# A change to a kernel

A Trainium2 kernel in raw Bass. Each change is traced through the code before it is run; then its result is given, and at the end why.

## The inputs

From the reference program:

~~~python
D_MODEL = 1024
BATCH = 1
SEQ = 256
DEPTH = 1
HEAD_DIM = 64
SCALE = HEAD_DIM ** -0.5
NEG_INF = -1e30
EPS = 1e-6
A_GROUPS = ((128, 1), (512, 4), (2048, 16))
A_HEADS_PER_GROUP = 4
A_HEADS = A_HEADS_PER_GROUP * len(A_GROUPS)
A_WIDTH = A_HEADS * HEAD_DIM
A_OUT = A_HEADS_PER_GROUP * HEAD_DIM
A_BLOCK = max(w // d for w, d in A_GROUPS)
LRU_WIDTH = D_MODEL // 2
LRU_BLOCKS = 8
LRU_BLOCK_DIM = LRU_WIDTH // LRU_BLOCKS
CONV_WIDTH = 4
LRU_C = 8.0
C_HEADS = 8
C_WIDTH = C_HEADS * HEAD_DIM
MOBA_BLOCK = 256
MOBA_TOPK = 3
MOBA_Q_CHUNK = 32
REL_BUCKETS = 32
REL_MAX_DIST = 2048
REL_HEADS = A_HEADS + C_HEADS
FFN_HIDDEN = -(-8 * D_MODEL // (3 * 256)) * 256
IN_SIZES = (A_WIDTH, A_WIDTH, A_WIDTH, LRU_WIDTH, LRU_WIDTH, C_WIDTH, C_WIDTH, C_WIDTH, 3 * D_MODEL)
IN_COLS = sum(IN_SIZES)
DEPTH_2 = 2
ROPE_THETA = 10000.0
Q_BLOCK = 128
A_HEADS_2 = 8
A_KV_HEADS = 2
A_WINDOW = 128
B_HEADS = 4
IDX_HEADS = 4
IDX_DIM = 64
IDX_TOPK_MAX = 256
C_HEADS_2 = 4
C_NOPE = 64
def setup_inputs(seed=0):
    out = dict(first_inputs(seed))
    for name, value in second_inputs(seed + 1).items():
        if name != "x":
            out[name + "_2"] = value
    return out
def setup_inputs(seed=0):
    import zlib
    import numpy as np
    out = dict(_drawn_inputs(seed))
    spreads = {}
    factors = {'lru_ba': 8.0,
     'lru_bx': 6.514,
     'attn_sinks_2': 5.63,
     'c_q_norm_g_2': 4.216,
     'c_kv_norm_g_2': 8.0}
    for name, (base, spread) in spreads.items():
        noise = np.random.default_rng([zlib.crc32(name.encode()), seed]).standard_normal(out[name].shape)
        drawn = base * np.exp(spread * noise) if base else spread * noise
        out[name] = jnp.asarray(drawn.astype(out[name].dtype))
    for name, factor in factors.items():
        out[name] = (out[name] * factor).astype(out[name].dtype)
    return out
~~~

## The kernel

This version passes the check below. Parts that the changes do not touch are left out, as marked.

~~~python
import math
from contextlib import ExitStack
import numpy as np
import concourse.bass as bass
from concourse import mybir
F32 = mybir.dt.float32
F32R = mybir.dt.float32r
ALU = mybir.AluOpType
ACT = mybir.ActivationFunctionType
AX = mybir.AxisListType
P = 128
S = 256
TT = S // P
D = 1024
KD = D // P
NEG = -1e30
SEL = -3e38
HD = 64
A_HEADS, A_GROUPS, A_PER = 12, 3, 4
C_HEADS = 8
# ... lines 21 to 39 left out
TW = 2048
COL_TILES = [0, 3, 6, 1, 4, 7, 2, 5, 8] + list(range(9, 31))
N_COL = len(COL_TILES)
G_LATE = 28
T_PA, T_PB, T_PC, T_WO = 31, 32, 34, 36
T_FFN = 40
FFN_E = FFN // 256
T_L = T_FFN + 3 * FFN_E
# ... lines 48 to 126 left out
                add(i % RAW, 4 if kind == "P" else 2, pair_at, pair_tile(l, kind, e, part))
            else:
                add(i % RAW, 1 if kind == "D" else 2, at, moe_tile(l, kind, e, part))
# ... lines 130 to 143 left out
L_COLS = [4, 5, 6, 7, 0, 1, 2, 3]
L_WIDTHS = [min(256, IN2 - tile * 256) for tile in L_COLS]
# ... lines 146 to 160 left out
SLOTS = 3 * P
# ... lines 162 to 204 left out
    def __init__(self, eng, sem, base=0, per=0, turn=0):
        self.eng, self.sem, self.base, self.per, self.turn, self.n = eng, sem, base, per, turn, 0
# ... lines 207 to 215 left out
def build(nc, I, out):
    with ExitStack() as ctx:
        def sb(name, shape, dt=F32):
            return ctx.enter_context(nc.sbuf_tensor(name, shape, dt))
        def sem(name):
            return ctx.enter_context(nc.semaphore(name))
        ps = ctx.enter_context(nc.psum_tensor("ps", [P, 8, 512], F32))
# ... lines 223 to 225 left out
        whi = sb("whi", [P, 3, TW], F32R)
        wlo = sb("wlo", [P, 3, TW], F32R)
        act_both = sb("act_both", [P, KD, 2, S], F32R)
        act_hi, act_lo = act_both[:, :, 0, :], act_both[:, :, 1, :]
# ... lines 230 to 233 left out
        x_tok = sb("x_tok", [P, TT, D])
# ... lines 235 to 241 left out
        moe_r = sb("moe_r", [P, arena_w], F32R)
        ident = cst[:, C_ID:C_ID + P]
# ... lines 244 to 307 left out
        xg_hi = moe_r[:, 0:KD * SLOTS].rearrange("p (k s) -> p k s", k=KD)
        xg_lo = moe_r[:, KD * SLOTS:2 * KD * SLOTS].rearrange("p (k s) -> p k s", k=KD)
        m0 = o1 + 5376
        put = moe_r[:, m0:m0 + TT * SLOTS].rearrange("p (t s) -> p t s", t=TT)
# ... lines 312 to 319 stand in the diff
        cnt8 = carve(m1 + 256, 32)
# ... lines 321 to 330 left out
        gsl_pair = carve(m1 + 440 + TW + 36, 2)
# ... lines 332 to 335 left out
        gsl = carve(m1 + 416, 5, 4)
        inside = carve(m1 + 436, TT)
        raw_more = [carve(m1 + 440, TW), carve(2 * KD * SLOTS, TW), carve(2 * KD * SLOTS + TW, TW)]
# ... lines 339 to 341 left out
            return raw[:, raw_slot(c + 3 * v) if isinstance(v, int) else c % 3, :]
# ... lines 343 to 348 stand in the diff
        prod_at = [pbuf[:, 1, 0:256], pbuf[:, 1, 256:512]]
# ... lines 350 to 393 left out
        hi_made, lo_made, tile_used = sem("hi_made"), sem("lo_made"), sem("tile_used")
# ... lines 395 to 398 left out
        tr_full, tr_hi, tr_lo = sem("tr_full"), sem("tr_hi"), sem("tr_lo")
# ... lines 400 to 429 left out
        sink_l, sink_e = sem("sink_l"), sem("sink_e")
# ... lines 431 to 438 stand in the diff
        dve_seq, act_seq, pool_seq = sem("dve_seq"), sem("act_seq"), sem("pool_seq")
# ... lines 440 to 475 left out
        def unit_layer(i):
# ... lines 477 to 479 left out
            two = 1 if c < late else 2
# ... lines 481 to 604 left out
                        load(moe_tile(l, "D", e, part), 0, 2 * c, w_d[row(e)][:, :, part * c:(part + 1) * c])
                def pair_in(x, i):
                    n = pair_tile(l, "P", x, i)
# ... lines 608 to 628 left out
                        pair_tiles("D", MOE_SEQ[p - 2])
# ... lines 630 to 642 left out
        def _(pool):
# ... lines 644 to 693 left out
            for l in range(LAYERS):
# ... lines 695 to 720 left out
                def cols(c0, heads, dim=64):
# ... lines 722 to 747 left out
                pool.wait_ge(ring_free, l * 8 + (N_COL + 8))
# ... lines 749 to 754 left out
        def _(pe):
            link = Chain(pe, pe_seq)
            def tile_ready(c, v=0):
                pe.wait_ge(lo_made, v * 3 + (c + 1))
# ... lines 759 to 762 left out
            def cols_tile(c, v, bank, n, rows, parts=(0, 1)):
                tile_ready(c, v)
                s = c % 3
                wh = whi[:, s, 0:KD * n].rearrange("p (k c) -> p k c", k=KD)
                wl = wlo[:, s, 0:KD * n].rearrange("p (k c) -> p k c", k=KD)
                for part in parts:
                    m = slice(part * P, (part + 1) * P)
                    for k in range(KD):
                        f, g = k == 0, k == KD - 1
                        if rows:
                            o = ps[:, bank, part * 256:part * 256 + n]
                            last = three(o, act_hi[:, k, m], act_lo[:, k, m], wh[:, k, :], wl[:, k, :], f, g)
                        else:
                            o = ps[:, bank, part * 256:(part + 1) * 256]
                            last = three(o, wh[:, k, m], wl[:, k, m], act_hi[:, k, :], act_lo[:, k, :], f, g)
                if parts[-1] == 1:
                    last.then_inc(tile_used, 1)
            def down_tile(c, v, hi, lo, first, last):
                tile_ready(c, v)
                s = c % 3
                wh = whi[:, s, :].rearrange("p (k c) -> p k c", k=2)
                wl = wlo[:, s, :].rearrange("p (k c) -> p k c", k=2)
                for t in range(TT):
                    for half in range(2):
                        for k in range(2):
                            m, n = slice(t * P, (t + 1) * P), slice(half * 512, half * 512 + 512)
                            o = ps[:, 4 + 2 * t + half, :]
                            f, g = first and k == 0, last and k == 1
                            a, b, cc, d = hi[:, k, m], lo[:, k, m], wh[:, k, n], wl[:, k, n]
                            pe.matmul(o, a, cc, start=f, stop=False)
                            pe.matmul(o, a, d, start=False, stop=False)
                            x = pe.matmul(o, b, cc, start=False, stop=g)
                        if last and not (t and half):
                            x.then_inc(early_out, 1)
                x.then_inc(tile_used, 1)
            def turn(src, t, before, by_four=False):
                for half in range(2):
                    pe.wait_ge(tok_ready, before + 2 * t + half + 1)
                    for i in range(4):
                        k = 4 * half + i
                        cols = src[:, t, half * 512:half * 512 + 512].rearrange("p (d j) -> p j d", j=4)[:, i, :] if by_four else \
                            src[:, t, k * P:(k + 1) * P]
                        x = pe.transpose(ps[:, 2 * t + half, i * P:(i + 1) * P], cols, ident)
                    x.then_inc(tr_full, 1)
            def scores(u, n, lk):
                pe.wait_ge(l_ready, n - 1 if u["one_bank"] else n) if not (isinstance(n, int) and n == 0) else None
                if u["one_bank"]:
# ... lines 810 to 824 left out
            def keep_warm(bank, n, rows=idle_rows):
                for _ in range(n):
                    pe.matmul(ps[:, bank, :].rearrange("p (a b) -> p a b", a=2), rows[:, 0, 0:P], rows, start=True, stop=True)
# ... lines 828 to 871 left out
            def both_tile(c, v, bank, parts=(0, 1)):
                tile_ready(c, v)
                wh = whi[:, c % 3, :].rearrange("p (k c) -> p k c", k=KD)
                wl = wlo[:, c % 3, :].rearrange("p (k c) -> p k c", k=KD)
# ... lines 876 to 906 left out
            for s in range(N_COL):
# ... lines 908 to 953 left out
                if s == 28:
                    pe.wait_ge(o_ready, 14)
                    pe.wait_ge(pt_ready, 14)
                    for q in range(6):
                        src = o_a[:, :, q * P:(q + 1) * P] if q < 2 else o_c[:, :, (q - 2) * P:(q - 1) * P]
# ... lines 959 to 962 left out
            def project(c, banks_, kk, k0, last_bank=None):
                tile_ready(c)
                w = TW // kk
                wh = whi[:, c % 3, :].rearrange("p (k c) -> p k c", k=kk)
                wl = wlo[:, c % 3, :].rearrange("p (k c) -> p k c", k=kk)
# ... lines 968 to 1016 left out
            for l in range(LAYERS):
                v = l * (L_TILES // 3)
                lk = link
                if l == 0:
# ... lines 1021 to 1024 left out
                    tile_ready(T_L)
                    wh, wl = (x[:, T_L % 3, :].rearrange("p (k c) -> p k c", k=KD) for x in (whi, wlo))
                    for t in range(TT):
                        m = slice(t * P, (t + 1) * P)
                        for k in range(KD):
                            pe.wait_ge(k_lo, 8 + 4 * t + k // 2 + 1)
                            x = three(ps[:, N_COL % 2, t * 256:(t + 1) * 256], act_hi[:, k, m], act_lo[:, k, m], wh[:, k, :], wl[:, k, :],
# ... lines 1032 to 1045 stand in the diff
                    x.then_inc(tb_full, 1)
                def tb_wait(b):
# ... lines 1048 to 1052 left out
                def columns(n, parts=(0, 1)):
                    if n >= 2:
                        pe.wait_ge(ring_free, l * 8 + (N_COL + n - 1))
                    cols_tile(T_L + J_COL[n], v, (N_COL + n) % 2, L_WIDTHS[n], True, parts)
                def up_queries():
# ... lines 1058 to 1061 left out
                    wh = whi[:, s, 0:768].rearrange("p (k c) -> p k c", k=2)
                    wl = wlo[:, s, 0:768].rearrange("p (k c) -> p k c", k=2)
# ... lines 1064 to 1067 left out
                    x.then_inc(tile_used, 1)
                def up_keys():
# ... lines 1070 to 1074 left out
                    x.then_inc(tile_used, 1)
# ... lines 1076 to 1141 left out
                def route(t, half, products):
                    n = T_L + J_RT
                    wh = whi[:, n % 3, 0:128].rearrange("p (k c) -> p k c", k=KD)
                    wl = wlo[:, n % 3, 0:128].rearrange("p (k c) -> p k c", k=KD)
# ... lines 1146 to 1152 left out
                for i in range(U_PER + 3):
# ... lines 1154 to 1168 left out
                    if i == U_PER + 2:
                        pe.wait_ge(tr_lo, l * 12 + 2)
# ... lines 1171 to 1181 left out
                pe.wait_ge(tr_lo, l * 12 + 4)
# ... lines 1183 to 1188 left out
                for half in range(2):
                    pe.wait_ge(tr_lo, l * 12 + 5 + half)
# ... lines 1191 to 1194 left out
                for half in range(2):
                    pe.wait_ge(tr_hi, l * 12 + 7 + half)
                    route(1, half, (0, 1))
                    pe.wait_ge(tr_lo, l * 12 + 7 + half)
                    x = route(1, half, (2,))
                x.then_inc(tile_used, 1)
                pe.wait_ge(rt_exp, l + 1)
                for t in range(TT):
                    x = pe.transpose(ps[:, 5, t * 16:(t + 1) * 16], gt_sb[:, t * P:(t + 1) * P], ident[0:16, 0:16])
                x.then_inc(sc_turned, 1)
                keep_warm(7, 12)
                pe.wait_ge(one_ready, l + 1)
                ones, upper = cst[:, C_ONE:C_ONE + P], cst[:, C_UP:C_UP + P]
                pe.matmul(ps[:, 5, 32:36], ones, one_g[:, 0, :], start=True, stop=False)
# ... lines 1209 to 1232 stand in the diff
                    kk = 4 // parts
                    xs_hi, xs_lo = (act_hi, act_lo) if wide(e) else (xg_hi, xg_lo)
                    for part in range(parts):
                        n = moe_tile(l, kind, e, part)
                        tile_ready(n)
                        wh = whi[:, n % 3, 0:TW // parts].rearrange("p (two k c) -> p two k c", two=2, k=kk)
                        wl = wlo[:, n % 3, 0:TW // parts].rearrange("p (two k c) -> p two k c", two=2, k=kk)
# ... lines 1240 to 1251 left out
                        x.then_inc(tile_used, 1)
# ... lines 1253 to 1265 left out
                    n = pair_tile(l, "P", x, i)
# ... lines 1267 to 1303 left out
                def down(p):
# ... lines 1305 to 1307 left out
                    for part in range(parts):
                        n = moe_tile(l, "D", e, part)
# ... lines 1310 to 1312 left out
                        wh = whi[:, n % 3, 0:TW // parts].rearrange("p (c d) -> p c d", c=2)
                        wl = wlo[:, n % 3, 0:TW // parts].rearrange("p (c d) -> p c d", c=2)
# ... lines 1315 to 1325 left out
                        x.then_inc(tile_used, 1)
# ... lines 1327 to 1333 left out
                def last_down(t, half):
                    n = moe_tile(l, "D", MOE_SEQ[N_RUN - 1])
                    wh = whi[:, n % 3, :].rearrange("p (c d) -> p c d", c=2)
                    wl = wlo[:, n % 3, :].rearrange("p (c d) -> p c d", c=2)
                    d = slice(half * 512, half * 512 + 512)
                    for c in range(2):
# ... lines 1340 to 1347 stand in the diff
                    pair_tiles("A", MOE_SEQ[p])
                    if p >= 2:
                        if p - 2 == PUT_READ:
                            pe.wait_ge(putt_sb, l + 1)
                        down(p - 2)
                        pair_tiles("D", MOE_SEQ[p - 2])
                    if p >= 1:
# ... lines 1355 to 1361 stand in the diff
                    if p == PUT_AT:
                        bank_flushed(1)
                        for q in range(3):
                            for t in range(TT):
                                x = pe.transpose(ps[:, 6 + q // 2, q % 2 * 256 + t * P:q % 2 * 256 + (t + 1) * P],
                                                 put[:, t, q * P:(q + 1) * P].bitcast(F32), ident)
                        x.then_inc(putt_full, 1)
# ... lines 1369 to 1376 left out
                tile_ready(moe_tile(l, "D", MOE_SEQ[N_RUN - 1]))
# ... lines 1378 to 1383 left out
                last_down(1, 1).then_inc(tile_used, 1)
        @block.scalar
        def _(act):
            link = Chain(act, act_seq)
            def split_hi(c, v=0, n=TW):
# ... lines 1389 to 1391 left out
                    act.wait_ge(raw_in[c % 3], v * 16 + 16 * (c // 3 + 1))
                if not (isinstance(v, int) and c + 3 * v < 3):
                    act.wait_ge(tile_used, v * 3 + (c - 2))
                act.activation(whi[:, c % 3, 0:n], raw_of(c, v)[:, 0:n], ACT.Copy).then_inc(hi_made, 1)
            def turned_hi(n, dst):
                for t in range(TT):
                    for half in range(2):
                        act.wait_ge(tr_full, n * 4 + (2 * t + half + 1))
                        act.activation(dst[:, 4 * half:4 * half + 4, t * P:(t + 1) * P],
                                       ps[:, 2 * t + half, :].rearrange("p (k c) -> p k c", k=4), ACT.Copy).then_inc(tr_hi, 1)
            def exps(u, n):
                act.wait_ge(l_ready, n + 1)
                p = probs_at(u)
                if u["joint"]:
# ... lines 1406 to 1415 left out
            def probs_out(u, n):
# ... lines 1417 to 1420 left out
                act.activation(pt[:, 0:m], banks(2, 4)[:, 0:m], ACT.Copy).then_inc(pt_ready, 1)
            act.dma_start(ident, I["shape_consts"][:, 0:P]).then_inc(c_in, 16)
# ... lines 1423 to 1447 left out
            def evac(s):
                act.wait_ge(tile_used, s + 1)
                ct = COL_TILES[s]
                src = ps[:, s % 2, :].rearrange("p (a b) -> p a b", a=2)
                if ct < 3:
                    dst = qa[:, 2 * ct:2 * ct + 2, :]
                elif ct < 6:
                    dst = ka[:, 2 * (ct - 3):2 * (ct - 3) + 2, :]
                elif ct < 9:
                    dst = va[:, :, (ct - 6) * 256:(ct - 5) * 256]
                elif ct < 11:
# ... lines 1459 to 1461 left out
                    dst = xbp[:, 2 * (ct - 9):2 * (ct - 9) + 2, 3:3 + S]
                elif ct < 13:
                    dst = gb[:, 2 * (ct - 11):2 * (ct - 11) + 2, :]
                elif ct < 15:
                    dst = qc[:, 2 * (ct - 13):2 * (ct - 13) + 2, :]
                elif ct < 17:
                    dst = kc[:, 2 * (ct - 15):2 * (ct - 15) + 2, :]
                elif ct < 19:
                    dst = vc[:, :, (ct - 17) * 256:(ct - 16) * 256]
# ... lines 1471 to 1476 left out
                if ct < 3 or 13 <= ct < 15:
                    dst = dst.rearrange("p a (t q) -> p (a t) q", q=P)
# ... lines 1479 to 1538 left out
            for j in range(2):
                act.wait_ge(m_ready, j + 1)
                act.activation(act_hi[:, 4 * j:4 * j + 4, :], merged[:, 4 * j:4 * j + 4, :], ACT.Copy).then_inc(m_hi, 1)
# ... lines 1542 to 1548 left out
            def experts(c0, v0, count):
# ... lines 1550 to 1554 left out
                def hidden(e, c, v, dst=hid_hi):
                    act.wait_ge(t_ready, e + 1)
                    if c is not None:
                        act.wait_ge(tile_used, v * 3 + (c + 1))
                    act.activation(dst, f_t.rearrange("p (a b) -> p a b", a=2), ACT.Copy).then_inc(hid_h, 1)
# ... lines 1560 to 1577 left out
                split_hi(T_L)
                hidden(count - 1, None, 0, hid2_hi)
            experts(T_FFN, 0, FFN_E)
            for l in range(LAYERS):
                v = l * (L_TILES // 3)
                if l == 0:
                    split_hi(T_L + 1)
                    sum_squares(2)
                    for t in range(TT):
                        scaled_hi(2 * KD, 8 + 4 * t, slice(t * P, (t + 1) * P), True)
                else:
                    turned_hi(l * 3 - 1, act_hi)
                    act.wait_ge(tok_ready, l * 8)
                act.dma_start(sinks, rows_of(I["attn_sinks_2"][l])).then_inc(lay_in, 16)
                act.dma_start(c_g[:, 0:C_QR], rows_of(I["c_q_norm_g_2"][l])).then_inc(lay_in, 16)
                act.dma_start(c_g[:, C_QR:C_QR + C_KVR], rows_of(I["c_kv_norm_g_2"][l])).then_inc(lay_in, 16)
                act.dma_start(rbias, rows_of(I["router_bias_2"])).then_inc(lay_in, 16)
                def evac_h(n):
                    act.wait_ge(tile_used, l * L_TILES + (T_L + J_COL[n] + 1))
                    c0, src = L_COLS[n] * 256, ps[:, (N_COL + n) % 2, :].rearrange("p (a b) -> p a b", a=2)
                    if c0 < AK:
                        dst = h[:, :, 0:512].rearrange("p t (j b d) -> p t j b d", b=2, d=HD)[:, :, :, c0 // 256, :]
                        src = src.rearrange("p a (j d) -> p a j d", d=HD)
                    else:
                        dst, src = h[:, :, c0:c0 + L_WIDTHS[n]], src[:, :, 0:L_WIDTHS[n]]
                    act.activation(dst, src, ACT.Copy).then_inc(ring_free, 1)
                def block_out(b, pieces, bank=2, k=P):
                    act.wait_ge(tb_full, l * 10 + (b + 1))
                    for i, (dst, b0, n) in enumerate(pieces):
                        src = banks(bank, bank + 2)[0:k, b0 * P:(b0 + n) * P].rearrange("p (a b) -> p a b", b=S)
# ... lines 1608 to 1630 left out
                act.wait_ge(tile_used, l * L_TILES + (T_L + J_UQ + 1))
                for t in range(TT):
                    act.activation(q_c[:, t, :], ps[:, 4 + t, 0:384], ACT.Copy).then_inc(ukv_sb, 1)
# ... lines 1634 to 1636 left out
                act.wait_ge(tile_used, l * L_TILES + (T_L + J_UKV + 1))
                for t in range(TT):
                    act.activation(kv_c[:, t, :], ps[:, 6 + t, :], ACT.Copy).then_inc(ukv_sb, 1)
# ... lines 1640 to 1645 left out
                def mix_turned(half):
                    for t in range(TT):
                        act.wait_ge(tr_full, (l * 3) * 4 + (2 * half + t + 1))
                        act.activation(mix_hi[:, 4 * half:4 * half + 4, t * P:(t + 1) * P],
                                       ps[:, MIX_BANK[half][t], :].rearrange("p (k c) -> p k c", k=4), ACT.Copy).then_inc(tr_hi, 1)
# ... lines 1651 to 1671 left out
                for t in range(TT):
                    for half in range(2):
# ... lines 1674 to 1680 stand in the diff
                act.activation(rt[2][0:16, 0, 0:1], gt_sb[:, 0:1], ACT.Silu)
# ... lines 1682 to 1684 left out
                def gathered(k):
                    act.wait_ge(xg_full, l * KD + k + 1)
                    act.activation(xg_hi[:, k, 0:2 * P], ps[:, k, 0:2 * P], ACT.Copy).then_inc(xg_h, 1)
                def silu(p):
                    e = MOE_SEQ[p]
                    for q in range(2 if wide(e) else 1):
# ... lines 1691 to 1693 left out
                        else:
                            act.wait_ge(tile_used, moe_used(l, "B", e))
# ... lines 1696 to 1702 left out
                    act.wait_ge(pair_used, pair_tile(l, "P", x, 3) + 1)
                    act.activation(pair_silu_at, ps[:, PAIR_BANK, 0:256], ACT.Silu).then_inc(pair_silu, 1)
                def hidden_pair(x):
                    act.wait_ge(pair_turned, l * 2 + x + 1)
                    act.activation(hidden_pairs[:, x, :, :].rearrange("p c q -> p (c q)"), ps[:, 2, 0:256], ACT.Copy).then_inc(pair_hidden, 1)
                def out_rows(g):
# ... lines 1709 to 1711 left out
                    else:
                        act.wait_ge(tile_used, moe_used(l, "D", 4 * g + 7))
                    act.activation(xg_hi[:, :, g * P:(g + 1) * P], banks(b, b + 2).rearrange("p (k d) -> p k d", d=P),
                                   ACT.Copy).then_inc(y_hi, 1)
# ... lines 1716 to 1721 left out
                for n in range(FIRST_LOOP, len(MOE_ORDER) + 3):
# ... lines 1723 to 1739 left out
                    if (kind, e) == ("B", MOE_SEQ[PUT_AT]):
                        act.wait_ge(putt_full, l + 1)
                        act.activation(put_t[:, 0:3, :], banks(6, 8)[:, 0:768].rearrange("p (q t) -> p q t", q=3), ACT.Copy)\
                            .then_inc(putt_sb, 1)
# ... lines 1744 to 1747 left out
        def _(dve):
            link = Chain(dve, dve_seq)
            def split_lo(c, v=0, n=TW):
                dve.wait_ge(hi_made, v * 3 + (c + 1))
                dve.tensor_tensor(wlo[:, c % 3, 0:n], raw_of(c, v)[:, 0:n], whi[:, c % 3, 0:n].bitcast(F32), ALU.subtract)\
                    .then_inc(lo_made, 1)
            def stats(lk, t, half):
                lk(dve.bn_stats(st[:, t, 6 * half:6 * half + 6], x_tok[:, t, half * 512:half * 512 + 512]))
            def spread_of(lk, t, eps, square):
                lk(dve.bn_aggr(mv[:, t, :], st[:, t, :]))
                if square:
                    lk(dve.scalar_tensor_tensor(out=mv[:, t, 1:2], in0=mv[:, t, 0:1], scalar=mv[:, t, 0:1], in1=mv[:, t, 1:2],
                                                op0=ALU.mult, op1=ALU.add))
                dve.tensor_scalar(var[:, t:t + 1], mv[:, t, 1:2], eps, None, ALU.add).then_inc(var_ready, 1)
            def turned_lo_half(n, t, half):
                dve.wait_ge(tr_hi, n * 4 + (2 * t + half + 1))
                a = (slice(None), slice(4 * half, 4 * half + 4), slice(t * P, (t + 1) * P))
                dve.tensor_tensor(act_lo[a], ps[:, 2 * t + half, :].rearrange("p (k c) -> p k c", k=4), act_hi[a].bitcast(F32),
                                  ALU.subtract).then_inc(tr_lo, 1)
            def half_of(half):
                return slice(half * 512, half * 512 + 512)
            def logits(u, n, lk):
# ... lines 1770 to 1775 left out
                ins = dve.tensor_reduce(negm[:, slot, 0:m], p, AX.XY if u["joint"] else AX.X, ALU.max, negate=True)
# ... lines 1777 to 1784 left out
            def outs(u, n, lk):
# ... lines 1786 to 1792 left out
                src = pv_at(u).rearrange("p (n e) -> p n e", e=HD)
                r = spread(rden[:, slot, 0:m], 2, HD)
                if u["one_bank"]:
                    src, r = (x.rearrange("p (b j) e -> p b j e", b=2) for x in (src, r))
                dve.tensor_tensor(o, src, r, ALU.mult).then_inc(o_ready, 1)
            link(dve.memset(pt[:, 0:512], 1.0))
            dve.tensor_copy(mix_hi[:, 8:10, :].rearrange("p a b -> p (a b)"), pt[:, 0:512]).then_inc(warm_rows, 1)
            for t in range(TT):
                dve.wait_ge(sq_sum, t + 1)
                dve.tensor_scalar(var[:, t:t + 1], squares[:, t:t + 1], 1.0 / D, EPS_RMS, ALU.mult, ALU.add).then_inc(var_ready, 1)
# ... lines 1803 to 1805 left out
            for t in range(TT):
                dve.wait_ge(rstd_ready, t + 1)
                dve.tensor_scalar(diag[:, t, :], ident, rstd[:, t:t + 1], None, ALU.mult).then_inc(diag_set, 1)
# ... lines 1809 to 2004 left out
            def layer(l, last):
# ... lines 2006 to 2075 left out
                def mix_turned(half):
                    for t in range(TT):
                        dve.wait_ge(tr_hi, (l * 3) * 4 + (2 * half + t + 1))
                        m = mix_lo[:, 4 * half:4 * half + 4, t * P:(t + 1) * P]
                        dve.tensor_tensor(m, ps[:, MIX_BANK[half][t], :].rearrange("p (k c) -> p k c", k=4),
                                          mix_hi[:, 4 * half:4 * half + 4, t * P:(t + 1) * P].bitcast(F32), ALU.subtract).then_inc(tr_lo, 1)
# ... lines 2082 to 2112 left out
                for t in range(TT):
                    for half in range(2):
                        if t and half:
                            dve.wait_ge(tile_used, l * L_TILES + (T_L + J_WO + 4))
# ... lines 2117 to 2123 left out
                    else:
                        for part in range(2):
                            turned_lo_half(l * 3 + 1, 0, part)
                    dve.wait_ge(gln_in, l * 64 + 32)
                    dve.wait_ge(rstd_ready, l * 4 + 7 + t)
# ... lines 2129 to 2138 stand in the diff
                lk(dve.reciprocal(sc, sc))
                lk(dve.tensor_tensor(bi, sc, spread(rbias, 1, TT), ALU.add))
# ... lines 2141 to 2150 left out
                def ranks(n, r):
                    lk(dve.tensor_reduce(r, gt8[:, 0:16 * n].rearrange("p (a k) -> p a k", k=4), AX.X, ALU.add))
# ... lines 2153 to 2158 left out
                lk(dve.tensor_tensor(cntg, both[:, :, 0], both[:, :, 1], ALU.max))
                lk(dve.tensor_tensor(gsum, gsum, cntg, ALU.max))
# ... lines 2161 to 2167 stand in the diff
                lk(dve.max(sorted_key, key))
                lk(dve.tensor_copy(vec8, sorted_key))
                dve.tensor_scalar(vec8, vec8, 3, None, ALU.bitwise_and).then_inc(ord_ready, 1)
                dve.wait_ge(ord_ready, l + 1)
# ... lines 2172 to 2178 stand in the diff
                lk(dve.tensor_tensor(place, place, one_g, ALU.mult))
                lk(dve.tensor_reduce(pos, place, AX.X, ALU.add))
# ... lines 2181 to 2186 stand in the diff
                g3 = flat(gates_t).rearrange("p (g k) -> p g k", k=4)
# ... lines 2188 to 2190 left out
                lk(dve.tensor_reduce(rs[:, 0:2], gates_t, AX.X, ALU.add))
                lk(dve.reciprocal(rs[:, 0:2], rs[:, 0:2]))
                lk(dve.tensor_tensor(gates_t, gates_t, spread(rs[:, 0:2], 2, N_EXP), ALU.mult))
                lk(dve.tensor_reduce(g4, gates_t.rearrange("p t (g k) -> p t k g", k=4), AX.X, ALU.add))
                dve.tensor_copy(g4_hi, g4).then_inc(g4_h, 1)
                dve.wait_ge(g4_h, l + 1)
                dve.tensor_tensor(g4_lo, g4, g4_hi.bitcast(F32), ALU.subtract).then_inc(g4_l, 1)
# ... lines 2198 to 2201 left out
                def gathered(k):
                    dve.wait_ge(xg_h, l * KD + k + 1)
                    dve.tensor_copy(xg_pairs[:, k, :], ps[:, k, 2 * P:2 * P + 64])
                    dve.tensor_tensor(xg_lo[:, k, 0:2 * P], ps[:, k, 0:2 * P], xg_hi[:, k, 0:2 * P].bitcast(F32), ALU.subtract).then_inc(xg_l, 1)
# ... lines 2206 to 2213 left out
                def hidden(p):
# ... lines 2215 to 2217 left out
                    dve.tensor_tensor(w(hs_lo), ps[:, 2, 0:n * 256], w(hs_hi).bitcast(F32), ALU.subtract).then_inc(m_lo2, 1)
# ... lines 2219 to 2222 left out
                def out_rows(g):
                    b = DOWN_BANKS[GROUP_BANK[g]]
                    m = slice(g * P, (g + 1) * P)
                    dve.wait_ge(y_hi, l * 3 + Y_PLACE[g])
                    dve.tensor_tensor(xg_lo[:, :, m], banks(b, b + 2).rearrange("p (k d) -> p k d", d=P),
                                      xg_hi[:, :, m].bitcast(F32), ALU.subtract).then_inc(y_lo, 1)
                def flush(p):
                    add = add_scaled if p == FLUSH[0] else add_plain
                    for t in range(TT):
                        if t:
                            dve.wait_ge(tile_used, moe_used(l, "D", MOE_SEQ[p]))
                        else:
# ... lines 2235 to 2256 stand in the diff
                        split_lo(T_L + l * L_TILES + J_MOE + n, 0, TW // parts_of(*MOE_ORDER[n][0:2]))
                    if kind == "D" and MOE_SEQ.index(e) in GROUP_END:
# ... lines 2259 to 2265 left out
                    if kind == "D" and MOE_SEQ.index(e) in FLUSH and part == parts_of("D", e) - 1:
# ... lines 2267 to 2269 left out
                def add_out(t, half):
                    if t and half:
                        dve.wait_ge(tile_used, moe_used(l, "D", MOE_SEQ[N_RUN - 1]))
# ... lines 2273 to 2285 left out
                if last:
                    layer_norm(0, only=(1,))
                else:
                    for half in range(2):
                        turned_lo_half(l * 3 + 2, 0, half)
                dve.wait_ge(rstd_ready, l * 4 + 10)
                layer_norm(1)
                if not last:
                    for half in range(2):
                        turned_lo_half(l * 3 + 2, 1, half)
                    split_lo(T_L + 1, v + L_TILES // 3)
            for l in range(LAYERS):
                layer(l, l == LAYERS - 1)
_INS = ["x", "rel_bias", "g_mix", "w_in", "conv_w", "conv_b", "lru_wa", "lru_ba", "lru_wx", "lru_bx", "lru_lam", "p_a",
# ... lines 2300 to 2317 left out
~~~

## The check

Each version is built for the chip and then run in the instruction-level simulator with its race detector on. The run must end, and the outputs must be finite and agree with the reference within bounds. A version can fail by a data race, a semaphore race, a deadlock, NaN or inf, wrong values, a read of memory that it has not written, or a refusal by the build. The simulator fills memory that was never written with NaN and refuses most reads of bytes that still belong to an earlier tile. The race detector takes semaphore waits and drains, with what follows from them, as order. Queue order serves between TensorE's matmuls and transposes, except in the row-tile case below; on another engine it does not order a compute instruction's write after an earlier compute instruction's read, whatever the distance. It also counts as data races, when nothing orders them, two engines on one PSUM bank and 32-partition quadrant, reads included; two matmuls from different row tiles of one tiling mode into one bank and quadrant; and two Pool instructions in which different Q7 cores both read or both write the same 16 partitions, the cores being counted from each operand's start partition. A wait on an engine's compute instruction covers its earlier compute instructions. Most reads of SBUF or PSUM bytes last written under another tensor's name are refused, padding included.

## Change 1, to the kernel above

~~~diff
--- before.py
+++ after.py
@@ -312,8 +312,8 @@
         put_t = moe_r[:, m0 + 1280:m0 + 2048].rearrange("p (s t) -> p s t", s=3)
         hidden_pairs = carve(m0 + 768, 2, 2, P)
         xg_pairs = carve(m0 + 2048, KD, 64)
-        g4_hi = moe_r[:, m0 + 2560:m0 + 2568].rearrange("p (t k) -> p t k", t=TT)
-        g4_lo = moe_r[:, m0 + 2568:m0 + 2576].rearrange("p (t k) -> p t k", t=TT)
+        g4_both = moe_r[:, m0 + 2560:m0 + 2576].rearrange("p (t k) -> p t k", t=TT)
+        g4_hi, g4_lo = g4_both[:, :, 0:4], g4_both[:, :, 4:8]
         m1 = m0 + 2576
         gt8 = carve(m1, 128)
         eq8 = carve(m1 + 128, 128)
@@ -343,6 +343,10 @@
         def raw_pair(n):
             return raw_more[pair_slot(n) - 3] if pair_slot(n) >= 3 else raw[:, pair_slot(n), :]
         xt_hi, xt_lo = (x[:, 0:8, :].rearrange("p a b -> p (a b)").rearrange("p (t d) -> p t d", t=TT) for x in (mix_hi, mix_lo))
+        def by_rows(x, t):
+            return x[:, t, :].rearrange("p (h j d) -> p h j d", h=2, j=4)
+        def by_fours(x, t):
+            return x[:, t, :].rearrange("p (h d j) -> p h j d", h=2, j=4)
         hs_hi, hs_lo = (x[:, 8:10, :].rearrange("p a b -> p (a b)").rearrange("p (s c q) -> p s c q", s=2, c=2)
                         for x in (mix_hi, mix_lo))
         silu_at = [pbuf[:, 0, 0:256], pbuf[:, 0, 256:512]]
@@ -431,8 +435,8 @@
         rt_full, rt_exp, sc_turned, one_ready, counted, ord_ready, put_ready = (
             sem("rt_full"), sem("rt_exp"), sem("sc_turned"), sem("one_ready"), sem("counted"), sem("ord_ready"), sem("put_ready"))
         xt_h, xt_l, xg_full, xg_h, xg_l = sem("xt_h"), sem("xt_l"), sem("xg_full"), sem("xg_h"), sem("xg_l")
-        putt_full, putt_sb, g4_h, g4_l, gsl_sb = (
-            sem("putt_full"), sem("putt_sb"), sem("g4_h"), sem("g4_l"), sem("gsl_sb"))
+        putt_full, putt_sb, g4_h, g4_l, gsl_full, gsl_sb = (
+            sem("putt_full"), sem("putt_sb"), sem("g4_h"), sem("g4_l"), sem("gsl_full"), sem("gsl_sb"))
         m_gu, m_silu, m_prod, m_turned, m_hi2, m_lo2 = (
             sem("m_gu"), sem("m_silu"), sem("m_prod"), sem("m_turned"), sem("m_hi2"), sem("m_lo2"))
         y_hi, y_lo, flushed, row_done, tok_out = sem("y_hi"), sem("y_lo"), sem("flushed"), sem("row_done"), sem("tok_out")
@@ -1032,14 +1036,24 @@
                                       k == 0, k == KD - 1)
                     x.then_inc(tile_used, 1)
                 else:
-                    keep_warm(2, 4)
-                    turn(x_tok, 0, l * 8 - 4)
-                    keep_warm(4, 6)
-                    pe.wait_ge(tr_lo, l * 12 - 2)
-                    cols_tile(T_L, v, N_COL % 2, L_WIDTHS[0], True, (0,))
-                    turn(x_tok, 1, l * 8 - 4)
-                    pe.wait_ge(tr_lo, l * 12)
-                    cols_tile(T_L, v, N_COL % 2, L_WIDTHS[0], True, (1,))
+                    tile_ready(T_L, v)
+                    s = (T_L + 3 * v) % 3
+                    wh, wl = (x[:, s, 0:KD * L_WIDTHS[0]].rearrange("p (k c) -> p k c", k=KD) for x in (whi, wlo))
+                    for t in range(TT):
+                        m = slice(t * P, (t + 1) * P)
+                        o = ps[:, N_COL % 2, t * 256:t * 256 + L_WIDTHS[0]]
+                        keep_warm(4 + t, 4 if t == 0 else 2)
+                        turn(x_tok, t, l * 8 - 4)
+                        for half in range(2):
+                            pe.wait_ge(tr_hi, l * 12 + 2 * t + half - 3)
+                            for k in range(4 * half, 4 * half + 4):
+                                pe.matmul(o, act_hi[:, k, m], wh[:, k, :], start=k == 0, stop=False)
+                                pe.matmul(o, act_hi[:, k, m], wl[:, k, :], start=False, stop=False)
+                        for half in range(2):
+                            pe.wait_ge(tr_lo, l * 12 + 2 * t + half - 3)
+                            for k in range(4 * half, 4 * half + 4):
+                                x = pe.matmul(o, act_lo[:, k, m], wh[:, k, :], start=False, stop=k == KD - 1)
+                    x.then_inc(tile_used, 1)
                 def turns(items, b0=2, k=P):
                     for b, src in enumerate(items):
                         x = pe.transpose(banks(b0, b0 + 2)[0:k, b * P:(b + 1) * P], src, ident)
@@ -1209,24 +1223,26 @@
                 pe.matmul(ps[:, 5, 32:36], ones, one_g[:, 1, :], start=False, stop=True).then_inc(counted, 1)
                 pe.matmul(ps[:, 6, 0:8], upper, one_g.rearrange("p t g -> p (t g)"), start=True, stop=False)
                 pe.matmul(ps[:, 6, 4:8], ones, one_g[:, 0, :], start=False, stop=True).then_inc(counted, 1)
-                xk_hi, xk_lo = (x.rearrange("p t (h d j) -> p t h j d", h=2, j=4) for x in (xt_hi, xt_lo))
+                xk_hi, xk_lo = (x.rearrange("p t (k d) -> p t k d", k=KD) for x in (xt_hi, xt_lo))
                 keep_warm(7, 10)
                 pe.wait_ge(put_ready, l + 1)
-                pe.wait_ge(xt_l, l * 3 + 3)
+                pe.wait_ge(xt_l, l * 3 + 2)
+                n = 2 * P + 64
                 for k in range(KD):
-                    if k == KD - 1:
-                        pe.wait_ge(g4_l, l + 1)
-                        for q in range(3):
-                            o = ps[:, k, SLOTS + q * 4:SLOTS + q * 4 + 4]
-                            for t in range(TT):
-                                m = put[:, t, q * P:(q + 1) * P]
-                                pe.matmul(o, m, g4_hi[:, t, :], start=t == 0, stop=False)
-                                pe.matmul(o, m, g4_lo[:, t, :], start=False, stop=t == TT - 1)
+                    if k == KD // 2:
+                        pe.wait_ge(xt_l, l * 3 + 3)
                     for t in range(TT):
-                        n = 2 * P + 64
-                        pe.matmul(ps[:, k, 0:n], xk_hi[:, t, k // 4, k % 4, :], put[:, t, 0:n], start=t == 0, stop=False)
-                        x = pe.matmul(ps[:, k, 0:n], xk_lo[:, t, k // 4, k % 4, :], put[:, t, 0:n], start=False, stop=t == TT - 1)
+                        pe.matmul(ps[:, k, 0:n], xk_hi[:, t, k, :], put[:, t, 0:n], start=t == 0, stop=False)
+                        x = pe.matmul(ps[:, k, 0:n], xk_lo[:, t, k, :], put[:, t, 0:n], start=False, stop=t == TT - 1)
                     x.then_inc(xg_full, 1)
+                def gather_gates():
+                    pe.wait_ge(xg_l, l * KD + KD)
+                    pe.wait_ge(g4_l, l + 1)
+                    for q in range(3):
+                        o = ps[:, KD - 1, SLOTS + q * 8:SLOTS + q * 8 + 8]
+                        for t in range(TT):
+                            x = pe.matmul(o, put[:, t, q * P:(q + 1) * P], g4_both[:, t, :], start=t == 0, stop=t == TT - 1)
+                    x.then_inc(gsl_full, 1)
                 def half_hidden(kind, p):
                     e = MOE_SEQ[p]
                     parts = parts_of(kind, e)
@@ -1340,8 +1356,6 @@
                         x = three(ps[:, DOWN_BANKS[t] + half, :], hs_hi[:, t, c, :], hs_lo[:, t, c, :],
                                   wh[:, c, d], wl[:, c, d], False, c == 1)
                     return x
-                pe.wait_ge(xg_l, l * KD + 1)
-                keep_warm(0, 8)
                 pe.wait_ge(xg_l, l * KD + 2)
                 for p in range(N_RUN):
                     half_hidden("A", p)
@@ -1355,7 +1369,7 @@
                         turn_hidden(p - 1)
                     half_hidden("B", p)
                     if p == 0:
-                        pe.wait_ge(xg_l, l * KD + KD)
+                        gather_gates()
                     pair_tiles("B", MOE_SEQ[p])
                     if p in PAIR_TURN_AT:
                         turn_pair(PAIR_TURN_AT.index(p))
@@ -1674,7 +1688,7 @@
                         act.wait_ge(tr_full, (l * 3 + 1) * 4 + (2 * t + half + 1))
                         act.activation(act_hi[:, 4 * half:4 * half + 4, t * P:(t + 1) * P],
                                        ps[:, 2 * t + half, :].rearrange("p (k c) -> p k c", k=4), ACT.Copy).then_inc(tr_hi, 1)
-                    act.activation(xt_hi[:, t, :], x_tok[:, t, :], ACT.Copy).then_inc(xt_h, 1)
+                    act.activation(by_rows(xt_hi, t), by_fours(x_tok, t), ACT.Copy).then_inc(xt_h, 1)
                 act.wait_ge(tile_used, l * L_TILES + (T_L + J_RT + 1))
                 act.activation(gt_sb, ps[0:16, 4, 0:S], ACT.Exp, scale=-1.0).then_inc(rt_exp, 1)
                 act.wait_ge(rt_exp, l + 1)
@@ -2129,10 +2143,11 @@
                     layer_norm(t, 1 + t)
                 for half in range(2):
                     turned_lo_half(l * 3 + 1, 1, half)
-                def rest_of(t, c):
+                def rest_of(t, halves):
                     dve.wait_ge(xt_h, l * 2 + t + 1)
-                    dve.tensor_tensor(xt_lo[:, t, c], x_tok[:, t, c], xt_hi[:, t, c].bitcast(F32), ALU.subtract).then_inc(xt_l, 1)
-                rest_of(0, slice(0, D))
+                    dve.tensor_tensor(by_rows(xt_lo, t)[:, halves, :, :], by_fours(x_tok, t)[:, halves, :, :],
+                                      by_rows(xt_hi, t)[:, halves, :, :].bitcast(F32), ALU.subtract).then_inc(xt_l, 1)
+                rest_of(0, slice(0, 2))
                 dve.wait_ge(sc_turned, l + 1)
                 sc, bi, _ = rt
                 lk(dve.tensor_scalar(sc, ps[:, 5, 0:32].rearrange("p (t e) -> p t e", t=TT), 1.0, None, ALU.add))
@@ -2161,7 +2176,7 @@
                 beaten(gsum, 2)
                 ranks(2, cntg)
                 dve.tensor_scalar(flat(one_g), cntg, 0.5, None, ALU.is_lt).then_inc(one_ready, 1)
-                rest_of(1, half_of(0))
+                rest_of(1, slice(0, 1))
                 dve.wait_ge(counted, l * 2 + 1)
                 lk(dve.scalar_tensor_tensor(out=key.rearrange("p (a b) -> p a b", a=2), in0=spread(ps[:, 5, 32:36], 1, 2), scalar=4.0,
                                             in1=cst[:, C_G8:C_G8 + 8].rearrange("p (a b) -> p a b", a=2), op0=ALU.mult, op1=ALU.add))
@@ -2172,7 +2187,6 @@
                 lk(dve.tensor_tensor(above, spread(key[:, 0:4], 1, 4), spread(key[:, 0:4], 2, 4), ALU.is_gt))
                 lk(dve.tensor_reduce(rank, above, AX.X, ALU.add))
                 lk(dve.scalar_tensor_tensor(out=at_g, in0=rank, scalar=1.0, in1=rank, op0=ALU.min, op1=ALU.add))
-                rest_of(1, half_of(1))
                 dve.wait_ge(counted, l * 2 + 2)
                 lk(dve.scalar_tensor_tensor(out=place, in0=spread(at_g, 1, TT), scalar=float(P),
                                             in1=ps[:, 6, 0:8].rearrange("p (t g) -> p t g", t=TT), op0=ALU.mult, op1=ALU.add))
@@ -2181,6 +2195,7 @@
                 for t in range(TT):
                     ins = dve.tensor_scalar(put[:, t, :], cst[:, C_SLOT:C_SLOT + SLOTS], pos[:, t:t + 1], None, ALU.is_equal)
                 ins.then_inc(put_ready, 1)
+                rest_of(1, slice(1, 2))
                 dve.tensor_scalar(inside, pos, float(S), None, ALU.is_lt)
                 beaten(flat(bi), 8)
                 ranks(8, cnt8)
@@ -2235,22 +2250,26 @@
                             dve.wait_ge(row_done, l * len(FLUSH) + FLUSH.index(p) + 1)
                         add(t, 0, DOWN_BANKS[t])
                         add(t, 1, DOWN_BANKS[t]).then_inc(flushed, 1)
+                def gathered_gates():
+                    dve.wait_ge(gsl_full, l + 1)
+                    dve.tensor_reduce(gsl[:, 2:5, :], ps[:, KD - 1, SLOTS:SLOTS + 24].rearrange("p (q two k) -> p q k two", q=3, two=2),
+                                      AX.X, ALU.add).then_inc(gsl_sb, 1)
+                    dve.wait_ge(gsl_sb, l * 3 + 1)
+                    for b in range(2):
+                        dve.tensor_copy(gsl_pair[64 * b:64 * b + 64, :], gsl[64 * b:64 * b + 64, 4, :].rearrange("p (x b) -> p x b", b=2)[:, :, b])\
+                            .then_inc(gsl_sb, 1)
+                    dve.wait_ge(gsl_sb, l * 3 + 3)
                 gathered(0)
                 gathered(1)
                 split("A", MOE_SEQ[0])
                 split("B", MOE_SEQ[0])
                 for k in range(2, KD):
                     gathered(k)
-                dve.tensor_copy(gsl.rearrange("p q k -> p (q k)")[:, 8:20], ps[:, KD - 1, SLOTS:SLOTS + 12]).then_inc(gsl_sb, 1)
-                dve.wait_ge(gsl_sb, l * 3 + 1)
-                for b in range(2):
-                    dve.tensor_copy(gsl_pair[64 * b:64 * b + 64, :], gsl[64 * b:64 * b + 64, 4, :].rearrange("p (x b) -> p x b", b=2)[:, :, b])\
-                        .then_inc(gsl_sb, 1)
-                dve.wait_ge(gsl_sb, l * 3 + 3)
                 for n in range(FIRST_LOOP, len(MOE_ORDER) + 3):
                     kind, e, part = MOE_ORDER[n - 3]
                     if n == MOE_AT["B", MOE_SEQ[1], 0]:
                         product(0)
+                        gathered_gates()
                     if kind == "B" and e != MOE_SEQ[0]:
                         product(MOE_SEQ.index(e))
                     if n < len(MOE_ORDER):
~~~

### Trace

1. Hunks in order.
 - `g4_both`: 16 columns at m0+2560, viewed [2, 8]; `g4_hi` and `g4_lo` become its halves.
 - `by_rows`, `by_fours`: new views of `xt_*` and `x_tok`.
 - `gsl_full`: new semaphore.
 - PE start of layer l > 0: `turn` and `cols_tile` become an inline loop over bank `N_COL % 2`, with waits on `tr_hi` and `tr_lo`; `keep_warm` uses banks 4 and 5.
 - PE gather: `xk_*` contiguous, split `xt_l` waits, gates moved into `gather_gates` (bank 7, columns 384 to 407).
 - PE: `xg_l` wait for 1 and `keep_warm(0, 8)` removed; `gather_gates()` called at p == 0.
 - ACT: `xt_hi` written in permuted order.
 - DVE: `rest_of` uses the new views; its third call moves after `put_ready`.
 - DVE: the `gsl` copy becomes `gathered_gates`, called after `product(0)`.

2. Gate layout. `g4_both` covers m0+2560 to m0+2576, the same 16 words, with hi at 0:4 and lo at 4:8 of each t. `tensor_copy(g4_hi, g4)` and the subtract write both halves before `g4_l`. Output column q*8 + two*4 + k matches `"p (q two k) -> p q k two"`, and the X reduction yields [3, 4] into `gsl[:, 2:5, :]`. VectorE may read fp32 PSUM. Columns 384+24 = 408 fit in 512. Closed.

3. xt permutation. Old operand k = 4h+j took column h*512 + 4d + j. Now `by_fours(x, t)[h, j, d]` reads that column and `by_rows` stores it at h*512 + j*128 + d, which is k*128 + d. The halves add up: `rest_of(0, 0:2)` gives `xt_l` 1, `rest_of(1, 0:1)` gives 2, `rest_of(1, 1:2)` gives 3. PE waits l*3+2 for k = 0..3, which reads h = 0 only, and l*3+3 at k = 4. The third call does not depend on PE beyond what already preceded it, so no cycle. Operands have three free dimensions, as the `one_bank` operands in `outs` have. Closed.

4. Gates in time. Does `gather_gates` hit bank 7 while it is read? PE waits `xg_l >= l*KD + KD`; that increment is on DVE's last read of bank 7 and follows ACT's via `xg_h`. `start` at q = 0 clears bits, not the finished data. DVE's `gathered_gates` waits `gsl_full`, which PE raises after B of `MOE_SEQ[0]`; `product(0)` just before it needs that B anyway. `g4_l` comes earlier on DVE. No cycle. The next B tile's `split_lo` follows `gathered_gates`, so PE's `down(0)` at p = 2 comes after the read. Does `product(0)` read `gsl[:, 2:5]` too early? Its body is left out; PE runs A and B of `MOE_SEQ[0]` after only `xg_l` 2, so that expert takes `act_hi`, not the gathered slots, which points to the token gates. No fault is visible.

5. Layer start, l = 1, deadlock. `tile_ready(T_L, v)` now precedes turn(0). In the old code it preceded turn(1) by way of `cols_tile` part 0, so the split had to come before `layer_norm(1)` finished. Printed DVE lines from `turned_lo_half(l * 3 + 2, 0, half)` on hold only `split_lo(T_L + 1, ...)`; the `T_L` split is therefore earlier, in left-out lines. ACT's matching `split_hi` likewise must precede `turned_hi(l * 3 - 1, act_hi)`. No cycle follows.

6. Layer start, counts. `turned_hi(2, ...)` raises `tr_hi` from 8 to 9, 10, 11, 12 for (t, half) = (0,0), (0,1), (1,0), (1,1). PE waits 12 + 2t + half - 3: 9, 10, then 11, 12. `tr_lo` has the same numbers. Operand `act_hi[:, k, m]` for k = 0..3 is ready at 9. The SBUF side is right.

7. Layer start, banks. `COL_TILES` has 9 + 22 = 31 entries, so `N_COL % 2` = 1 and `o = ps[:, 1, t*256 : t*256+256]`. `turn(x_tok, 0, ...)` writes `ps[:, 2 * t + half, ...]`: half 0 to bank 0, half 1 to bank 1, all 512 columns. Is bank 1 free when the first matmul into `o` issues?
 - PE finishes turn(0), with `tr_full` raised twice.
 - PE waits `tr_hi >= 9`. That is ACT's copy of bank 0 only.
 - PE issues `pe.matmul(o, act_hi[:, 0, m], wh[:, 0, :], start=True, ...)` into bank 1, columns 0:256.
 - ACT's next instruction is the activation that reads `ps[:, 1, :]` for half 1, raising `tr_hi` to 10. PE has not waited for it.
 - DVE's `turned_lo_half(2, 0, 1)` reads `ps[:, 1, :]` after `tr_hi` 10 and raises `tr_lo` to 10. PE waits for that only before its `act_lo` pass, after all sixteen hi matmuls for t = 0.

8. Does anything else order them? The old code waited `tr_lo >= l*12 - 2` = 10 before `cols_tile(..., (0,))`, after both bank 1 readers; that wait is gone. No semaphore goes from ACT's half 1 read to PE before the wait for 10, which sits behind the k = 0..3 matmuls. The Trainium skill's PSUM page states that TensorE writing and ScalarE or VectorE reading one bank and quadrant together is a `PSUM_COLLISION`, unarbitrated. Here even the same bytes are overwritten: columns 0:256 hold transposed k = 4 and 5. The order is missing on every schedule. `DEPTH_2 = 2` matches the two-layer structure, so the l = 1 branch is built.

9. For t = 1, turn writes banks 2 and 3 and `o` is bank 1 columns 256:512. By then PE has waited `tr_lo` 10, so it is clear. `keep_warm(4, 4)` now comes before turn(0)'s `tok_ready` wait, on a bank that `down_tile` and the last down use; whether `add_out` has read it depends on where the left-out `T_L` split stands, so it stays open as a second, possible race.

10. Weighing. The gate and xt changes hold on the printed lines. The bank 1 overwrite is certain: an unordered PE write against ACT's read of half 1, and against DVE's read. Wrong values would follow too, but the race detector should report first. The forecast is a data race at the start of the second layer.

Verdict before the run: it fails with a data race (chance of passing: 4 in 100).

### Result

The version failed with a data race.

~~~text
PsumBankConflict: PSUM bank conflict (core 0): PE WRITE(ps) and the earlier DVE READ(ps) both use PSUM bank 4, partitions 0-31, and nothing orders them: the earlier instruction is DVE instruction #613 and engine PE is only synchronized with DVE instructions through #612.
Prior Instruction I-10201 : DVE TensorTensor wait:S[tok_out]>=1 out=[dt.float32@x_tok_set:[[2048, 128], [1, 512]]] in=[dt.float32@x_tok_set:[[2048, 128], [1, 512]], dt.float32@ps_set+2048:[[4096, 128], [1, 512]]] op=AluOpType.add  update:S[dve_seq]++1
Current Instruction I-5901 :  PE Matmult wait:S[lo_made]>=128 out=[dt.float32@ps_set+2048:[[4096, 128], [1, 512]]] in=[dt.float32r@mix_hi_set+2048:[[2560, 128], [1, 512]], dt.float32r@mix_hi_set+2048:[[2560, 128], [1, 128]]] start_tensor_calc=True stop_tensor_calc=True tile_size=(128, 128) tile_position=(0, 0) 
~~~

## Trying a fix

Step 9 found this: `keep_warm(4 + t, ...)` at t = 0 is PE's bank 4 write behind `lo_made` 128; the read is DVE #613, beyond #612. Bank 2 there and bank 4 behind turn 0 restore the working order. Steps 7 and 8's bank 1 overwrite needs `tr_lo` 10.

~~~diff
--- before.py
+++ after.py
@@ -1043,6 +1043,8 @@
                         m = slice(t * P, (t + 1) * P)
                         o = ps[:, N_COL % 2, t * 256:t * 256 + L_WIDTHS[0]]
-                        keep_warm(4 + t, 4 if t == 0 else 2)
+                        keep_warm(2 + 2 * t, 4 if t == 0 else 2)
                         turn(x_tok, t, l * 8 - 4)
+                        if t == 0:
+                            pe.wait_ge(tr_lo, l * 12 - 2)
                         for half in range(2):
                             pe.wait_ge(tr_hi, l * 12 + 2 * t + half - 3)
~~~

Before turn 0 the warm matmuls now use bank 2, as in the passing kernel; bank 4 is touched only after turn 0's `tok_ready` waits. The `tr_lo` wait for 10 covers both readers of bank 1, and DVE raises it before it needs turn 1, so no cycle arises. The hi-first order for t = 1 stays. No count changes. The remaining risk is an ordering fault in the second layer's changed gate path, over left-out lines. Chance of passing: 86 in 100.

The patched version passed the check.

The run confirms the patch as a whole; it was not run on a chip. No run tested the new `tr_lo` wait alone, and none reported bank 1. The patch's first changed line puts bank 2 before turn 0 and leaves bank 4's filler behind turn 0's waits; its added wait orders the bank 1 matmuls after both readers. At t = 0 the hi matmuls no longer overlap the lo subtracts; t = 1 keeps that. Another bank for `o`, matched in `evac_h`, could keep both, if free. "Step 9 found this" overstates: that step left the race open.

## Why change 1 failed

The rule is the check's, and the chip's too: PE may write a PSUM bank and quadrant that DVE reads only when something orders the two, such as a semaphore wait. Before the change `turn(x_tok, 0, l * 8 - 4)` stood ahead of `keep_warm(4, 6)`, so its `tok_ready` waits came between the expert add, very likely `add_out(0, 0)`, and the filler. In the changed code only `tile_ready` stands right before the filler, and the message has PE ordered with DVE through #612 alone, while the read is #613. A chip would be harmed: the filler can also replace the sums before the add reads them (not run).

The trace in hindsight. The outcome was reached by another cause than the reported one. Step 10, "The bank 1 overwrite is certain", ranks bank 1 first; the report names bank 4, met earlier. Steps 7 and 8 still describe a second real fault from printed lines (not run), which the patched version orders by its `tr_lo` wait.

Step 9 named `keep_warm(4, 4)` but left it open, resting on the left-out `T_L` split; the message settles it as a race.

Step 7, "only before its `act_lo` pass", is false: the `tr_lo` wait for 10 lies inside that pass, after 16 + 4 = 20 matmuls. Step 5, "before `layer_norm(1)` finished", is false: the old order only required the split before `turned_lo_half(l * 3 + 2, 1, 0)`.

To carry over. When filler matmuls, or any other PSUM writes, are moved ahead of a wait, check who last reads the bank they write and whether a wait still standing before them covers that read; here `tok_ready` inside `turn` had done so.
